# A change to a kernel

A Trainium2 kernel in Tile. Each change is traced through the code before it is run; then its result is given, and at the end why.

## The inputs

From the reference program:

~~~python
D_MODEL = 1024
BATCH = 1
SEQ = 1024
DEPTH = 2
MIX_WIDTH = D_MODEL
ATTN_WIDTH = MIX_WIDTH // 2
POOL_WIDTH = MIX_WIDTH - ATTN_WIDTH
HEAD_DIM = 64
N_HEADS = ATTN_WIDTH // HEAD_DIM
N_KV_HEADS = 2
GROUP = N_HEADS // N_KV_HEADS
KV_WIDTH = N_KV_HEADS * HEAD_DIM
WINDOW = 128
BLOCK = 128
ROT_DIM = HEAD_DIM // 4
ROPE_THETA = 500000.0
POOL_WINDOWS = (2, 4, 8, 16)
N_POOL_GROUPS = len(POOL_WINDOWS)
POOL_GROUP_WIDTH = POOL_WIDTH // N_POOL_GROUPS
IN_WIDTH = ATTN_WIDTH + 2 * KV_WIDTH + POOL_WIDTH
D_FF = ((int(np.ceil(8 * D_MODEL / 3)) + 255) // 256) * 256
N_MOD = 6
EPS = 1e-6
NEG_INF = -1e30
kernel_name = "hybrid_swa_sink_pool_swiglu_block"
_drawn_inputs = setup_inputs
def setup_inputs(seed: int = 0) -> dict:
    key = jax.random.key(seed)
    ks = jax.random.split(key, 20)
    f32 = jnp.float32
    def nrm(k, shape, scale):
        return jax.random.normal(k, shape, f32) * scale
    x = jax.random.normal(ks[0], (BATCH, SEQ, D_MODEL), f32)
    c = jax.random.normal(ks[1], (BATCH, D_MODEL), f32)
    offsets = jax.random.randint(ks[2], (BATCH, 1), 0, 4096, dtype=jnp.int32)
    positions = (offsets + jnp.arange(SEQ, dtype=jnp.int32)[None, :]).astype(jnp.int32)
    return {
        "x": x,
        "c": c,
        "positions": positions,
        "ada_w": nrm(ks[3], (DEPTH, D_MODEL, N_MOD * D_MODEL), D_MODEL ** -0.5),
        "ada_b": nrm(ks[4], (DEPTH, N_MOD * D_MODEL), 0.02),
        "w_in": nrm(ks[5], (DEPTH, D_MODEL, IN_WIDTH), D_MODEL ** -0.5),
        "b_in": nrm(ks[6], (DEPTH, IN_WIDTH), 0.02),
        "sinks": nrm(ks[7], (DEPTH, N_HEADS), 1.0),
        "pool_w": nrm(ks[8], (DEPTH, N_POOL_GROUPS, POOL_GROUP_WIDTH, POOL_GROUP_WIDTH), POOL_GROUP_WIDTH ** -0.5),
        "pool_scale": 1.0 + nrm(ks[9], (DEPTH, POOL_WIDTH), 0.1),
        "w_out": nrm(ks[10], (DEPTH, MIX_WIDTH, D_MODEL), MIX_WIDTH ** -0.5),
        "w_gate": nrm(ks[11], (DEPTH, D_MODEL, D_FF), D_MODEL ** -0.5),
        "w_up": nrm(ks[12], (DEPTH, D_MODEL, D_FF), D_MODEL ** -0.5),
        "w_down": nrm(ks[13], (DEPTH, D_FF, D_MODEL), D_FF ** -0.5),
        "g_pre_mix": 1.0 + nrm(ks[14], (DEPTH, D_MODEL), 0.02),
        "g_post_mix": 1.0 + nrm(ks[15], (DEPTH, D_MODEL), 0.02),
        "g_pre_ffn": 1.0 + nrm(ks[16], (DEPTH, D_MODEL), 0.02),
        "g_post_ffn": 1.0 + nrm(ks[17], (DEPTH, D_MODEL), 0.02),
    }
def setup_inputs(seed=0):
    import zlib
    import numpy as np
    out = dict(_drawn_inputs(seed))
    spreads = {}
    factors = {'b_in': 4.744,
     'sinks': 8.0,
     'g_pre_mix': 4.015,
     'g_post_mix': 3.755,
     'g_pre_ffn': 3.639,
     'g_post_ffn': 4.664}
    for name, (base, spread) in spreads.items():
        noise = np.random.default_rng([zlib.crc32(name.encode()), seed]).standard_normal(out[name].shape)
        drawn = base * np.exp(spread * noise) if base else spread * noise
        out[name] = __import__('jax').numpy.asarray(drawn.astype(out[name].dtype))
    for name, factor in factors.items():
        out[name] = (out[name] * factor).astype(out[name].dtype)
    return out
~~~

## The kernel

This version passes the check below. Parts that the changes do not touch are left out, as marked.

~~~python
import math
from contextlib import ExitStack
import numpy as np
import concourse.bass as bass
import concourse.tile as tile
from concourse import mybir
from concourse.masks import make_identity
from concourse._compat import with_exitstack
F32 = mybir.dt.float32
F32R = mybir.dt.float32r
BF16 = mybir.dt.bfloat16
I32 = mybir.dt.int32
AF = mybir.ActivationFunctionType
ALU = mybir.AluOpType
PSUM = bass.MemoryType.PSUM
DRAM = bass.MemoryType.DRAM
P = 128
S = 1024
D = 1024
DEPTH = 2
NH = 8
NKV = 2
GRP = NH // NKV
HD = 64
ATT = NH * HD
KVW = NKV * HD
QK = ATT + KVW
QKV = ATT + 2 * KVW
POOLW = D - ATT
INW = QKV + POOLW
DFF = 2816
NFF = DFF // P
NPAIR = NFF // 2
KD = D // P
T = 512
NT = T // P
NHALF = S // T
WINDOWS = (2, 4, 8, 16)
HALO = 16
UW = 576
EPS = 1e-6
THETA = 500000.0
ROT = HD // 4
RH = ROT // 2
NEG = -1e30
SCALE = HD ** -0.5
RSQRT_MAGIC = 1597463007.0
ROUND_MAGIC = 12582912.0
def two_pi_parts():
    parts, rest = [], 2.0 * math.pi
    for _ in range(6):
        step = 2.0 ** (math.floor(math.log2(rest)) - 5)
        part = math.floor(rest / step) * step
        parts.append(part)
        rest -= part
    parts.append(float(np.float32(rest)))
    return parts
# ... lines 58 to 80 left out
):
    nc = tc.nc
    const = ctx.enter_context(tc.tile_pool(name="const", bufs=1))
    small = ctx.enter_context(tc.tile_pool(name="small", bufs=1))
    sb = ctx.enter_context(tc.tile_pool(name="sb", bufs=1))
    ps = ctx.enter_context(tc.tile_pool(name="ps", bufs=1, space=PSUM))
    dr = ctx.enter_context(tc.tile_pool(name="dr", bufs=1, space=DRAM))
    SMALL = dict(junk=1, st=12, rs=8, ss=4, halo=8, rows=1, cols=2, colp=4, sk=2)
    SHARED = dict(hT=8, fn=4, raw=2, hi=3, lo=3, sa=2, sb=2, ar=2, ada=1, ph=3, G=1)
    REGIONS = dict(
        mix=dict(cfa=2, cfb=2, qkv=5, bqkv=1, uT=4, pt=2, vz=5, rt=1, qT=1, pth=2, pwh=1, pwl=1),
        up=dict(t2=8, t1=8, t3=8, b22=8, t4=8),
        down=dict(one_b21=1, two_b21=5, one_b12=1, two_b12=5, one_b22=1, two_b22=5, bh=5, bl=2),
    )
    now = {}
    def region(name):
        if "pool" in now:
            now.pop("pool").release()
        if name:
            now.update(name=name, pool=tc.alloc_tile_pool(name=name, bufs=1, reuse_waits="tile"))
    def t_(tag, shape, dt=F32):
        if tag in SMALL:
            return small.tile(shape, dt, tag=tag, name=tag, bufs=SMALL[tag])
        if tag in SHARED:
            return sb.tile(shape, dt, tag=tag, name=tag, bufs=SHARED[tag])
        return now["pool"].tile(shape, dt, tag=tag, name=tag, bufs=REGIONS[now["name"]][tag])
    WIDE = dict(raw=2048, hi=1024, lo=1024)
    def part(tag, n=512):
        tile_, used = now.get(tag, (None, WIDE[tag]))
        if used + n > WIDE[tag]:
            tile_, used = t_(tag, [P, WIDE[tag]], F32 if tag == "raw" else F32R), 0
        now[tag] = (tile_, used + n)
        return tile_[:, used : used + n]
    region("mix")
    def acc_bank():
        return ps.tile([P, 512], F32, tag="acc", name="acc", bufs=4)
    def msc_bank():
        return ps.tile([P, 512], F32, tag="msc", name="msc", bufs=3)
    eye = t_("G", [P, D])[:, :P]
    make_identity(nc, eye)
    NB = S // P
    pos_i = const.tile([P, NB], I32, name="pos_i")
    nc.gpsimd.dma_start(pos_i, positions[0].rearrange("(t p) -> p t", p=P))
    ones_r = const.tile([P, 1], F32R, name="ones_r")
    picks = const.tile([P, 7], F32R, name="picks")
    c_raw = const.tile([P, KD], F32, name="c_raw")
    c_act = const.tile([P, KD], F32, name="c_act")
    ident_r = const.tile([P, P], F32R, name="ident")
# ... lines 129 to 138 left out
    mask = const.tile([P, 2 * P], F32, name="mask")
# ... lines 140 to 149 left out
    tpos = const.tile([P, HALO], I32, name="tpos")
    nc.gpsimd.iota(tpos, pattern=[[1, HALO]], base=1, channel_multiplier=0)
    rcnt = const.tile([P, len(WINDOWS), HALO], F32, name="rcnt")
# ... lines 153 to 158 left out
    cos_t = const.tile([P, NB, RH], F32, name="cos_t")
    sin_t = const.tile([P, NB, RH], F32, name="sin_t")
    ang = t_("pt", [P, NB, RH])
    turns = t_("pt", [P, NB, RH])
    pos_f = const.tile([P, NB], F32, name="pos_f")
    inv_freq = (THETA ** (-np.arange(0, ROT, 2) / ROT)).astype(np.float32)
    def rotary_angles():
# ... lines 166 to 175 left out
        nc.vector.tensor_scalar(cos_t, cos_t, -1.0, math.pi / 2.0, op0=ALU.mult, op1=ALU.add)
        for g, w in enumerate(WINDOWS):
            nc.vector.tensor_scalar(rcnt[:, g, :], tpos, float(w), None, op0=ALU.min)
        nc.vector.reciprocal(rcnt, rcnt)
    def rotary_tables(prev):
        for table in (sin_t, cos_t):
            after(nc.scalar.activation(table, table, AF.Sin), prev)
    recent = {}
    def split(hi, lo, src):
        a = nc.scalar.activation(hi, src, AF.Copy)
        v = nc.vector.tensor_sub(lo, src, hi.bitcast(F32))
        for ins, prev in zip((a, v), recent.get("hold", ())):
            after(ins, prev)
        recent["cast"], recent["split"] = a, v
    def weight(*srcs):
        raw = part("raw")
        for psl, view, src in srcs:
            dst = raw[psl]
            if view:
                dst = dst.rearrange("p (a b) -> p a b", a=view)
            nc.sync.dma_start(dst, src)
        hi, lo = part("hi"), part("lo")
        split(hi, lo, raw)
        return hi, lo
    def after(ins, prev):
        tc.add_manual_dep(
            ins.ins, prev.ins.name,
            mybir.DependencyInfo(mybir.DependencyClass.NoSync, mybir.DependencyReason.DATA),
            reason="order on the same engine",
        )
    def one_ahead(makers):
        makers = iter(makers)
        held = [next(makers)()]
        def ask():
            now_ = held.pop()
            for make in makers:
                held.append(make())
                break
            return now_
        return ask
    ALLP = slice(0, P)
    tiles = [slice(t * P, (t + 1) * P) for t in range(NT)]
    def mm3(dst, lh, ll, rh, rl, first, last, prev=None):
        ins = nc.tensor.matmul(dst, lh, rh, start=first, stop=False)
        if prev is not None:
            after(ins, prev)
        nc.tensor.matmul(dst, lh, rl, start=False, stop=False)
        return nc.tensor.matmul(dst, ll, rh, start=False, stop=last)
# ... lines 224 to 231 left out
        for _ in range(3):
# ... lines 233 to 237 left out
    def ada_sum(l, n0, got, whole=False):
        src = ada_w[l].rearrange("(p j) n -> p j n", j=KD)
        acc, ws = None, []
        for j in range(0, KD + 2, 2):
            for i, w in enumerate(ws, j - 2):
                if i == 0:
                    acc = t_("ada", [P, 512])
# ... lines 245 to 263 left out
    NROW = 6 * KD + 2 * KD + 4 + 4
    def load_col_rows(l):
        rows = t_("rows", [P, P])[:NROW]
        r = 0
        for src, n in (
            (ada_b[l], 6 * KD), (g_pre_mix[l], KD), (g_pre_ffn[l], KD),
            (pool_scale[l], 4), (b_in[l, QKV:INW], 4),
        ):
            nc.sync.dma_start(rows[r : r + n, :], src.rearrange("(r p) -> r p", p=P))
            r += n
        return rows
    def cols_of(rows):
        bank = msc_bank()
        nc.tensor.transpose(bank[:, :NROW], rows, ident[:NROW, :NROW])
        cols = t_("cols", [P, NROW])
        nc.vector.tensor_copy(cols, bank[:, :NROW])
        return cols
    FIRST_BLOCKS = (
        (0, 1, ("cfa",), 4), (1, 1, ("cfa",), 4), (2, 2, ("cfb",) * 2, 4),
        (4, 2, ("sa", "sa", "sb", "sb"), 2), (6, 2, ("cfa",) * 2, 4),
    )
    def ada_first_load(b):
# ... lines 286 to 289 left out
        ws = []
        for i, tag in enumerate(tags):
            w = t_(tag, [P, nj, 2, cw])
            for j in range(0, nj, step):
                for m, part in enumerate((1, 0)):
                    c0 = part * D + k0 * P
                    nc.sync.dma_start(
# ... lines 297 to 300 left out
    def ada_first_sum(acc, ws, js):
        for j in js:
            c_ = c_act[:, j : j + 1]
            if j == 0:
                last = nc.vector.tensor_scalar(acc, ws[j], c_, None, op0=ALU.mult)
            else:
                last = nc.vector.scalar_tensor_tensor(acc, ws[j], c_, acc, op0=ALU.mult, op1=ALU.add)
            after(last, recent["summed"])
            recent["summed"] = last
        return last
    def ada_first_row(ws):
        bank = msc_bank()[0:1, : ws[0].shape[1]]
        for j in range(KD):
            nc.tensor.matmul(bank, c_act[:, j : j + 1], ws[j], start=j == 0, stop=j == KD - 1)
        row = t_("ar", [P, 512])[0:1, : ws[0].shape[1]]
        recent["row"] = nc.scalar.activation(row, bank, AF.Copy)
        return row
    def ada_first_ab(b, acc, cols, ab):
        k0, nk = FIRST_BLOCKS[b][:2]
        bank = msc_bank()
# ... lines 321 to 324 left out
        o = slice(k0, k0 + nk)
        for m, part in enumerate((1, 0)):
            nc.vector.tensor_add(
                ab[:, m, o], bank[:, nk * m : nk * (m + 1)], cols[:, part * KD + k0 : part * KD + k0 + nk]
            )
        ada_scale(ab, 0, o, cols)
    def ada_scale(ab, sub, o, cols):
        g0 = 6 * KD + sub * KD
        nc.vector.scalar_tensor_tensor(
            ab[:, 0, o], ab[:, 0, o], 1.0, cols[:, g0 + o.start : g0 + o.stop], op0=ALU.add, op1=ALU.mult
        )
    def ada_pair(l, sub, cols, ab):
        held = {}
        def close(r, hi, lo):
            if r == 0:
                held["bank"] = msc_bank()
            dst, pick = held["bank"][0:4, :], picks[:, 3 - r : 7 - r]
            nc.tensor.matmul(dst, pick, hi, start=r == 0, stop=False)
            nc.tensor.matmul(dst, pick, lo, start=False, stop=r == 3)
            if r < 3:
                return
            rows = t_("ar", [P, 512])[0:4]
            nc.scalar.activation(rows, dst, AF.Copy)
            bank = msc_bank()
            for i in range(4):
                nc.tensor.transpose(bank[:, 4 * i : 4 * i + 4], rows[:, i * P : (i + 1) * P], ident[0:4, 0:4])
            tv = bank[:, 0:16].rearrange("p (i m o) -> p m o i", i=4, m=2)
            for m in range(2):
                k0 = (3 * sub + 1 - m) * KD
                nc.vector.tensor_add(
                    ab[:, m, :].rearrange("p (o i) -> p o i", o=2), tv[:, m],
                    cols[:, k0 : k0 + KD].rearrange("p (o i) -> p o i", o=2),
                )
            ada_scale(ab, sub, slice(0, KD), cols)
        return [
            (l, (3 * sub + 1 - r // 2) * D + r % 2 * 512, lambda hi, lo, r=r: close(r, hi, lo))
            for r in range(4)
        ]
    def ada_columns(l, sub, cols, ab):
        def close(r, acc):
            bank = msc_bank()
            for i in range(4):
                nc.tensor.matmul(
                    bank[:, i : i + 1], acc[:, i * P : (i + 1) * P], ones[:, 0:1], start=True, stop=True
                )
            m, o = r // 2, slice(r % 2 * 4, r % 2 * 4 + 4)
            k0 = (3 * sub + 1 - m) * KD
            nc.vector.tensor_add(ab[:, m, o], bank[:, 0:4], cols[:, k0 + o.start : k0 + o.stop])
            if m == 0:
                ada_scale(ab, sub, o, cols)
        return [
            (l, (3 * sub + 1 - r // 2) * D + r % 2 * 512, lambda acc, r=r: close(r, acc), True)
            for r in range(4)
        ]
    gates = {}
    def ada_gate(l, sub):
        gates[l, sub] = row = dr.tile([1, D], F32, tag="gate", name="gate", bufs=2 * DEPTH)
        def close(half, hi, lo):
            n0 = (3 * sub + 2) * D + half * 512
            o = slice(half * 512, half * 512 + 512)
            gb = t_("ar", [P, 512])[0:1]
            gg = t_("ar", [P, 512])[0:1]
            nc.sync.dma_start(gb, ada_b[l : l + 1, n0 : n0 + 512])
            nc.sync.dma_start(gg, (g_post_ffn if sub else g_post_mix)[l : l + 1, o])
            bank = msc_bank()
            nc.tensor.matmul(bank[0:1, :], picks[:, 3:4], hi, start=True, stop=False)
            nc.tensor.matmul(bank[0:1, :], picks[:, 3:4], lo, start=False, stop=True)
            nc.vector.tensor_add(gb, bank[0:1, :], gb)
            nc.vector.tensor_mul(gb, gb, gg)
            nc.sync.dma_start(row[:, o], gb)
        return [
            (l, (3 * sub + 2) * D + half * 512, lambda hi, lo, half=half: close(half, hi, lo))
            for half in range(2)
        ]
    def load_gate(l, sub):
        G = t_("G", [P, D])
        nc.sync.dma_start(G, gates[l, sub].to_broadcast([P, D]))
        return G
    ADA = KD // 2 + 1
    def ada_stream(jobs):
        for l, n0, close, *whole in jobs:
            got = []
            yield from ada_sum(l, n0, got, *whole)
            close(*got)
    spill = {}
    for h in range(NHALF):
        spill[h] = x[0, h * T : (h + 1) * T, :]
    def square_sum(ss, t, i, src):
        junk = t_("junk", [P, 512], BF16)
        recent["square"] = nc.scalar.activation(
            junk, src, AF.Square, accum_out=ss[:, 2 * t + i : 2 * t + i + 1]
        )
    def inv_rms(ss):
        n = ss.shape[1] // 2
        sm = t_("rs", [P, 8])
        nc.vector.tensor_reduce(
            sm[:, :n], ss.rearrange("p (t i) -> p t i", i=2), axis=mybir.AxisListType.X, op=ALU.add
        )
        return rsqrt_mean(sm[:, :n], n)
    def square_sum_v(ss, t, i, src, junk):
        ins = nc.vector.tensor_tensor_reduce(
            out=junk, in0=src, in1=src, scale=1.0, scalar=0.0, op0=ALU.mult, op1=ALU.add,
            accum_out=ss[:, 2 * t + i : 2 * t + i + 1],
        )
        after(ins, ident_made)
    def stats(xs, ss, ts=range(NT), junk=None):
        for t in ts:
            for i in range(2):
                src = xs[t][:, i * 512 : (i + 1) * 512]
                if junk is not None and i == 0:
                    square_sum_v(ss, t, i, src, junk)
                else:
                    square_sum(ss, t, i, src)
        return inv_rms(ss) if ts[-1] == NT - 1 else None
    def normalise(xs, rstd, into=None, cs=slice(0, D), hold=None):
        xs = [xt[:, cs] for xt in xs]
        into = [xt[:, cs] for xt in into] if into else xs
        for t in range(NT):
            if t % 2 == 0:
                last = ins = nc.vector.tensor_scalar(into[t], xs[t], rstd[:, t : t + 1], None, op0=ALU.mult)
            else:
                recent["scaled"] = ins = nc.scalar.activation(into[t], xs[t], AF.Copy, scale=rstd[:, t : t + 1])
            if hold:
                after(ins, hold[1 - t % 2])
        return last
    def pre_norm_raw(k, ab, prev, xs, hf=None, bank=None):
        if bank is None:
            bank = transposed(k, prev, xs)
        hf = part("raw") if hf is None else hf
        scale, shift = ab[:, 0, k : k + 1], ab[:, 1, k : k + 1]
        nc.scalar.activation(hf, bank, AF.Identity, bias=shift, scale=scale)
        return hf
    def transposed(k, prev, xs):
        src = [xt[:, k * P : (k + 1) * P] for xt in xs]
        bank = msc_bank()
        for t in range(NT):
            ins = nc.tensor.transpose(bank[:, t * P : (t + 1) * P], src[t], ident)
            if prev is not None:
                after(ins, prev)
        return bank
    def pre_norm_piece(k, ab, prev, xs, keep=None, hf=None, bank=None):
        hf = pre_norm_raw(k, ab, prev, xs, hf, bank)
        if keep is not None:
            nc.sync.dma_start(keep, hf)
        both = t_("hT", [P, 2 * T], F32R)
        hi, lo = both[:, 0:T], both[:, T : 2 * T]
        split(hi, lo, hf)
        return hi, lo
    def wide_tiles(tag):
        xs = []
        for _ in range(NT // 2):
            big = t_(tag, [P, 4, T]).rearrange("p (t i) n -> p t (i n)", t=2)
            xs += [big[:, i, :] for i in range(2)]
        return xs
    def load_residual(h, tag="cfa"):
        xs = wide_tiles(tag)
        for t in range(NT):
            nc.sync.dma_start(xs[t], spill[h][t * P : (t + 1) * P, :])
        return xs
    def post_norm(h, fn, ss, xs):
        rstd = inv_rms(ss)
        yield
        new = dr.tile([T, D], F32, tag=f"x{h}", name=f"x{h}", bufs=2)
        sq = t_("rs", [P, 8])
        for t in range(NT):
            for i in range(2):
                cs = slice(i * 512, (i + 1) * 512)
                nc.vector.scalar_tensor_tensor(
                    fn[t][:, cs], fn[t][:, cs], rstd[:, t : t + 1], xs[t][:, cs], op0=ALU.mult, op1=ALU.add
                )
                square_sum(sq, t, i, fn[t][:, cs])
            nc.sync.dma_start(new[t * P : (t + 1) * P, :], fn[t])
            yield
        spill[h] = new
        normalise(fn, inv_rms(sq))
        yield
    def scaled_add(fn, rstd, G, xt):
        nc.vector.scalar_tensor_tensor(fn, fn, rstd, G, op0=ALU.mult, op1=ALU.mult)
        nc.vector.tensor_add(fn, fn, xt)
    def post_ffn(h, fn, ss, G, into=None):
        rstd = inv_rms(ss)
        new = dr.tile([T, D], F32, tag=f"x{h}", name=f"x{h}", bufs=2)
# ... lines 507 to 519 left out
        yield
    def inv_rms_ahead(s0, ahead):
        a, r, y, z = (t_("rs", [P, 8])[:, :1] for _ in range(4))
        nc.vector.scalar_tensor_tensor(a, s0, 1.0 / D, ahead, op0=ALU.mult, op1=ALU.add)
        nc.scalar.activation(r, a, AF.Sqrt)
        nc.vector.reciprocal(y, r)
        nc.vector.scalar_tensor_tensor(z, y, -0.5, a, op0=ALU.mult, op1=ALU.mult)
        nc.vector.tensor_mul(z, z, y)
        nc.vector.scalar_tensor_tensor(y, z, 1.5, y, op0=ALU.add, op1=ALU.mult)
        return y
    def finish(h, t, fn, ss, G, xt=None, ahead=None):
        rstd = inv_rms(ss[:, 2 * t : 2 * t + 2]) if xt is None else inv_rms_ahead(ss[:, 2 * t : 2 * t + 1], ahead)
        rows = slice(t * P, (t + 1) * P)
        for i in range(2):
# ... lines 534 to 543 left out
    def natural_proj(fn, left, wsrc, ss, G):
        K = len(left)
        lows = {}
        for nh in range(2):
# ... lines 548 to 563 left out
            for t in range(NT):
                square_sum(ss, t, nh, banks[t])
                nc.vector.tensor_mul(fn[t][:, cs], banks[t], G[:, cs])
    def run(stream, steps=0, *others):
        others = [[o, n, 0] for o, n in others]
        i = 0
        for _ in stream:
            i += 1
            for o in others:
                while o[2] * steps < o[1] * i:
                    o[2] += 1
                    next(o[0], None)
    def drain(stream):
        for _ in stream:
            pass
    vz_zero = const.tile([P, HD], F32, name="vz_zero")
# ... lines 580 to 582 left out
    def kv_rows(l, k):
        return weight(
            (ALLP, 2, w_in[l, k * P : (k + 2) * P, ATT:QKV].rearrange("(a p) n -> p a n", p=P))
        )
    def q_rows(l, k):
        return weight((ALLP, None, w_in[l, k * P : (k + 1) * P, 0:ATT]))
    def u_rows(l, k):
        return weight((ALLP, None, w_in[l, k * P : (k + 1) * P, QKV:INW]))
    def all_rows(rows, l, step=1):
        return [lambda k=k: rows(l, k) for k in range(0, KD, step)]
# ... lines 593 to 611 left out
    def q_pass(l, hT, par, qkvs, ask, first=None):
        banks = [acc_bank() for _ in range(NT)]
        for k in range(KD):
            wh, wl = ask()
            hi, lo = hT[k]
            for t in range(NT):
                mm3(banks[t], hi[:, tiles[t]], lo[:, tiles[t]], wh, wl, k == 0, k == KD - 1)
                if first and k == 0 and t == 1:
                    first()
            yield
        for t in range(NT):
            nc.vector.tensor_add(qkvs[t][:, 0:ATT], banks[t], par["bq"][:, 0:ATT])
    def u_pass(l, h, hT, cols, uts, piece_read, ask):
        banks = [acc_bank() for _ in range(4)]
        for k in range(KD):
# ... lines 627 to 632 left out
        for g in range(4):
            ut = t_("uT", [P, UW])[:, : HALO + T]
            c0 = 6 * KD + 2 * KD + 4 + g
            nc.scalar.activation(ut[:, HALO:], banks[g], AF.Identity, bias=cols[:, c0 : c0 + 1])
            if h == 0:
                nc.gpsimd.memset(ut[:, 0:HALO], 0.0)
# ... lines 639 to 658 left out
    def att_keys(blk, qkv):
# ... lines 660 to 669 left out
        hi, lo = stk[:, :, 0:4:3, :], stk[:, :, 1:3, :]
# ... lines 671 to 685 left out
        if blk + 1 < NB:
            nxt = t_("sa", [P, NKV * 2, 2 * P], F32R)
            nc.scalar.activation(nxt[:, :, 0:P], bv, AF.Copy)
            attn["k", blk + 1] = nxt
    def att_queries(n, qkv):
        stk = part("hi").rearrange("p (i o d) -> p i o d", i=GRP, o=2)
# ... lines 692 to 703 left out
    def att_seen(blk):
        return slice(0 if blk else P, 2 * P)
# ... lines 706 to 755 left out
    def att_values(blk, n, u, probs, cat, t):
        if n == 0 and u == 0:
            attn["pv"] = ps.tile([P, 512], F32, tag="pv", name="pv", bufs=1)
# ... lines 759 to 778 left out
    ATT_STEPS = NT * NKV * 4 + 3
    def attention(h, qkvs, nsink, cat):
        NG = NT * NKV
        prev, late = None, []
        def flush():
            while late:
                att_values(*late.pop(0))
# ... lines 786 to 813 left out
    POOL_STEPS = len(WINDOWS) + 1
    def pool_mix(l, h, uts, cols, cat):
        raw = part("raw")
        nc.sync.dma_start(raw.rearrange("p (g d) -> p g d", g=4), pool_w[l].rearrange("g c d -> c g d"))
        pwh, pwl = (t_(tag, [P, 512], F32R) for tag in ("pwh", "pwl"))
        split(pwh, pwl, raw)
        def mapped(g, hi, lo_):
            bank = msc_bank()
            sl = slice(g * P, (g + 1) * P)
            mm3(bank, pwh[:, sl], pwl[:, sl], hi, lo_, True, True)
            sc = cols[:, 8 * KD + g : 8 * KD + g + 1]
            nc.scalar.activation(cat[:, g, :], bank, AF.Copy, scale=sc)
        late = None
        for g, w in enumerate(WINDOWS):
            u = uts[g]
            cur, width = u, 1
            n = HALO + T
            while width < w:
                nxt = t_("pt", [P, UW])[:, : HALO + T]
                lo = 2 * width - 1
                nc.vector.tensor_add(nxt[:, lo:n], cur[:, lo:n], cur[:, lo - width : n - width])
                cur = nxt
                width *= 2
            pooled = t_("pt", [P, UW])[:, : HALO + T][:, :T]
# ... lines 838 to 852 left out
    def mix_out(l, cats, G):
        order = [*range(GRP, KD), *range(GRP)]
        left = [cats[k // 4][:, k % 4, :] for k in order]
        def wsrc(i, nh):
            k = order[i]
            cs = slice(nh * 512, (nh + 1) * 512)
            if k < GRP:
                return (
                    (slice(0, HD), None, w_out[l, k * HD : (k + 1) * HD, cs]),
                    (slice(HD, P), None, w_out[l, (GRP + k) * HD : (GRP + k + 1) * HD, cs]),
                )
            return ((ALLP, None, w_out[l, k * P : (k + 1) * P, cs]),)
        fn = [t_("fn", [P, D]) for _ in range(NT)]
        ss = t_("ss", [P, 8])
        return fn, ss, natural_proj(fn, left, wsrc, ss, G)
    HK = KD // 2
    B11, B12, B21, B22, T1, T2, T3, T4 = "b11", "b12", "b21", "b22", "t1", "t2", "t3", "t4"
    LEFTS = ("a11", "a12", "a22", "s1", "s2", "s3", "s4")
    def up_right():
        return {
            name: [
                [t_(name, [P, T], F32R) for _ in range(2)] for _ in range(HK)
            ]
            for name in (T2, T1, T3, B22, T4)
        }
# ... lines 878 to 890 left out
    def double(hi, lo, right):
        banks = [acc_bank() for _ in range(2)]
        for m, bank in enumerate(banks):
            for k in range(HK):
                sl = slice((m * HK + k) * P, (m * HK + k + 1) * P)
                mm3(bank, hi[:, sl], lo[:, sl], *right[k], k == 0, k == HK - 1)
        return banks
    def up_rows(w, l, kh, c0, c1):
        return w[l, kh * HK * P : (kh + 1) * HK * P, c0 * P : c1 * P].rearrange("(a p) n -> p a n", p=P)
    def halves_of(pair):
        return pair[:, 0:512], pair[:, 512:1024]
    def gated(dst, g, u):
        nc.scalar.activation(g, g, AF.Silu)
        nc.vector.tensor_mul(dst, g, u)
    def up_firsts(l, pairs, ops, kept, xs):
        jobs = [(p, kh) for p in pairs for kh in range(2)]
        def operand(p, kh):
            raw, hi, lo = part("raw", 1024), part("hi", 1024), part("lo", 1024)
            for half, w in zip(halves_of(raw), (w_gate, w_up)):
                nc.sync.dma_start(half.rearrange("p (a b) -> p a b", b=P), up_rows(w, l, kh, 2 * p, 2 * p + 1))
            split(hi, lo, raw)
            return hi, lo
        nxt = operand(*jobs[0])
        yield
        for i, (p, kh) in enumerate(jobs):
            left = nxt
            if i + 1 < len(jobs):
                nxt = operand(*jobs[i + 1])
            banks = double(*left, ops[(B11, B21)[kh]])
            if kh == 0:
# ... lines 921 to 933 left out
    def up_pair(l, p, ops, kept, xs):
        raws = [part("raw", 2048).rearrange("p (a b) -> p a b", b=2 * P) for _ in range(2)]
        for kh in range(2):
            for m, w in enumerate((w_gate, w_up)):
                recent["raw"] = nc.sync.dma_start(
                    raws[kh][:, m * HK : (m + 1) * HK, :], up_rows(w, l, kh, 2 * p, 2 * p + 2)
                )
        (a11, a21), (a12, a22) = ((r[:, :, 0:P], r[:, :, P : 2 * P]) for r in raws)
        X, C, U, E = (t_(tag, [P, D]) for tag in ("fn", "sa", "fn", "sb"))
# ... lines 943 to 946 left out
        def times(src, right):
            hi, lo = part("hi", 1024), part("lo", 1024)
            split(*(d.rearrange("p (a b) -> p a b", b=P) for d in (hi, lo)), src)
            return double(hi, lo, ops[right])
        def added(dst, banks, src):
            for m, bank in enumerate(banks):
                nc.vector.tensor_add(halves_of(dst)[m], bank, halves_of(src)[m])
        def keep(name, src):
            nc.sync.dma_start(kept[name][:, p, :], src)
# ... lines 956 to 998 left out
    DOWN_GROUPS = [(0, 1)] + [(p, p + 2) for p in range(1, NPAIR, 2)]
    def down_loads(l):
        wd = {name: [] for name in (B11, B21, B12, B22)}
        rows = w_down[l].rearrange("(q o p) n -> o p q n", o=2, p=P)
        def load(name, g):
            odd, dh = int(name[1]) - 1, int(name[2]) - 1
            p0, p1 = DOWN_GROUPS[g]
            tag = "hT" if name == B11 else ("one_" if p1 == 1 else "two_") + name
            w = t_(tag, [P, p1 - p0, 512])
            wd[name].append(w)
            return nc.sync.dma_start(w, rows[odd][:, p0:p1, dh * 512 : (dh + 1) * 512])
        return wd, load
    def left_of(a, p0, p1, c0, c1):
        n, w = p1 - p0, c1 - c0
        raw, lh, ll = (
            part(tag, 2 * w).rearrange("p (i n) -> p i n", n=w)[:, :n, :] for tag in ("raw", "hi", "lo")
        )
        nc.sync.dma_start(raw, a[:, p0:p1, c0:c1])
        split(lh, ll, raw)
        return lh, ll
    def down_prelude(wd, kept):
        left = left_of(kept["a11"], *DOWN_GROUPS[0], 0, T)
        right = t_("ph", [P, 512], F32R), t_("ph", [P, 512], F32R)
        split(*right, wd[B11][0][:, 0, :])
        return left, right
    def down(l, wd, load, kept, fn, ended, last, prelude):
        (c11, c12), (c21, c22) = [[[c[:, i * 512 : (i + 1) * 512] for c in fn[h]] for i in range(2)] for h in range(2)]
        b11, b21, b12, b22 = (wd[n] for n in (B11, B21, B12, B22))
        def combine(dst, a, b):
            def sums(g):
                nc.vector.tensor_sub(dst[g], a[g], b[g])
                return dst[g]
            return sums
        def add(dst, a, b):
            nc.vector.tensor_add(dst, a, b)
        def copy(dst, src):
            nc.scalar.activation(dst, src, AF.Copy)
        def e1(t, bank):
            copy(c21[t], bank)
        def e2(t, bank):
            add(c11[t], bank, c21[t])
        def e5(t, bank):
            copy(c22[t], bank)
        def e6(t, bank):
            add(c21[t], bank, c21[t])
            add(c22[t], c22[t], c21[t])
        def e3(t, bank):
            add(c12[t], bank, c22[t])
        def e7(t, bank):
            add(c22[t], bank, c22[t])
            add(c21[t], bank, c21[t])
        def e4(t, bank):
            add(c21[t], bank, c21[t])
        jobs = [
            ("p1", "a11", b11.__getitem__, e1), ("p2", "a12", b21.__getitem__, e2),
            ("p5", "s1", combine(b12, b12, b11), e5), ("p6", "s2", combine(b12, b22, b12), e6),
            ("p3", "s4", b22.__getitem__, e3), ("p7", "s3", combine(b22, b12, b11), e7),
            ("p4", "a22", None, e4),
        ]
        right4 = combine(b21, b21, b12)
        def products(name, g, lh, ll, rights, banks, ts, evict, t0=None):
            p0, p1 = DOWN_GROUPS[g]
            n = p1 - p0
            whole = g in (1, len(DOWN_GROUPS) - 1)
            for some in [range(n)] if whole else [(i,) for i in range(n)]:
                for t in ts:
                    sl = tiles[t - (ts[0] if t0 is None else t0)]
                    for i in some:
                        mm3(
                            banks[t], lh[:, i, sl], ll[:, i, sl], *rights[i],
                            p0 + i == 0, p0 + i == NPAIR - 1,
                        )
                    if p1 == NPAIR and some[-1] == n - 1:
                        evict(t, banks[t])
                        ended(name, t)
        ahead = {"p1": B21, "p2": B12, "p5": B22}
        count = [0]
        for name, a, right, evict in jobs[:-1]:
            banks = [acc_bank() for _ in range(NT)]
            for g, (p0, p1) in enumerate(DOWN_GROUPS):
                n = p1 - p0
                if name == "p1" and g == 0:
                    (lh, ll), *rights = prelude
                else:
                    lh, ll = left_of(kept[a], p0, p1, 0, T)
                    src = right(g)
                    rights = []
                for i in range(len(rights), n):
                    rights.append((t_("bh", [P, 512], F32R), t_("ph" if count[0] % 5 < 3 else "bl", [P, 512], F32R)))
                    count[0] += 1
                    split(*rights[i], src[:, i, :])
                if name in ahead:
                    load(ahead[name], g)
                if name == "p7":
                    right4(g)
                products(name, g, lh, ll, rights, banks, range(NT), evict)
                for _ in range(n):
                    yield
        name, a, _, evict = jobs[-1]
        kept4 = []
        for ts in ((0, 1), (2, 3)) if last else (range(NT),):
            banks = {t: acc_bank() for t in ts}
            final = []
            for g, (p0, p1) in enumerate(DOWN_GROUPS):
                n = p1 - p0
                lh, ll = left_of(kept[a], p0, p1, ts[0] * P, (ts[-1] + 1) * P)
                if len(kept4) == g:
                    tag = "one_" if p1 == 1 else "two_"
                    pair = [t_(tag + b, [P, n, 512], F32R) for b in (B12, B22)]
                    split(*pair, b21[g])
                    kept4.append([[r[:, i, :] for r in pair] for i in range(n)])
                if last and g >= len(DOWN_GROUPS) - 3:
                    final.append((g, lh, ll))
                else:
                    products(name, g, lh, ll, kept4[g], banks, ts, evict)
                for _ in range(n):
                    yield
            for t in ts:
                for g, lh, ll in final:
                    products(name, g, lh, ll, kept4[g], banks, (t,), evict, ts[0])
    state = {}
    def layer_cols(l, rows=None):
        return dict(cols=cols_of(rows or load_col_rows(l)), abm=t_("colp", [P, 2, KD]), abf=t_("colp", [P, 2, KD]))
    def layer_rows(l, d):
        bq = t_("bqkv", [P, QKV])
        eng = nc.sync
        eng.dma_start(bq, b_in[l : l + 1, 0:QKV].to_broadcast([P, QKV]))
        sk = t_("sk", [P, NH])
        eng.dma_start(sk, sinks[l : l + 1, :].to_broadcast([P, NH]))
        nc.vector.tensor_scalar(sk, sk, -1.0, None, op0=ALU.mult)
        d["bq"], d["nsink"] = bq, sk
    rows0 = load_col_rows(0)
    wss = [ada_first_load(0)]
    xs = x0
    hts = {0: []}
    qkvs0 = [t_("qkv", [P, QKV]) for _ in range(NT)]
    pv = ps.tile([P, 512], F32, tag="pv", name="pv", bufs=1)
    par = layer_cols(0, rows0)
    acc = ada_first_row(wss[0])
    rotary_angles()
    rstd = stats(xs, t_("rs", [P, 8]), junk=t_("pth", [P, 512]))
    FIRST_COLS = (slice(0, P), slice(P, 2 * P), slice(2 * P, D))
    scaled = normalise(xs, rstd, cs=FIRST_COLS[0], hold=(recent["row"], recent["hot"]))
    recent["hold"] = recent["square"], scaled
    ask_q = one_ahead(all_rows(q_rows, 0))
    recent.pop("hold")
    def first_pieces(b):
        k0, nk = FIRST_BLOCKS[b][:2]
        bank = transposed(k0, None, xs)
        ada_first_ab(b, acc, par["cols"], par["abm"])
        for k in range(k0, k0 + nk):
            hf = t_("uT", [P, UW])[:, :T]
            hts[0].append(pre_norm_piece(k, par["abm"], None, xs, None, hf, bank))
            bank = None
    wss.append(ada_first_load(1))
    first_pieces(0)
    acc = ada_first_row(wss[1])
    recent["hold"] = recent["cast"], recent["split"]
    rest = []
    recent["summed"] = recent["split"]
    def second_piece():
        first_pieces(1)
        rest.extend((recent["cast"], recent["split"]))
    queries0 = q_pass(0, hts[0], par, qkvs0, ask_q, second_piece)
    normalise(xs, rstd, cs=FIRST_COLS[1], hold=recent["hold"])
    keys0 = kv_pass(0, hts[0], par, qkvs0, one_ahead(all_rows(kv_rows, 0, 2)), (pv, msc_bank()))
    NB0 = len(FIRST_BLOCKS)
    sums = None
    for b in range(NB0):
        k0, nk = FIRST_BLOCKS[b][:2]
        if b + 1 < NB0:
            if b:
                acc = t_("ar", [P, 512])[:, : 2 * P * FIRST_BLOCKS[b + 1][1]]
        for i in range(nk):
            next(queries0)
            recent.pop("hold", None)
            if b == 0:
                normalise(xs, rstd, cs=FIRST_COLS[2], hold=rest)
            elif b + 1 < NB0:
                last = ada_first_sum(acc, wss[b + 1], range(KD * i // nk, KD * (i + 1) // nk))
            elif i == 0:
                sq1 = t_("rs", [P, 8])
                stats(xs1, sq1, range(NT // 2))
            else:
                rstd1 = stats(xs1, sq1, range(NT // 2, NT))
            if i:
                continue
            if b + 2 < NB0:
                wss.append(ada_first_load(b + 2))
            elif b + 2 == NB0:
                xs1 = load_residual(1, "cfb")
            else:
                layer_rows(0, par)
        if 0 < b < NB0 - 1:
            first_pieces(b + 1)
        if (k0 + nk) % 2 == 0:
            next(keys0)
    normalise(xs1, rstd1)
    rotary_tables(recent["cast"])
    def ada_jobs(l):
        return ada_stream(ada_gate(l, 0) + ada_pair(l, 1, par["cols"], par["abf"]))
    FIRST = (3, NPAIR - 3)
    for l in range(DEPTH):
        cols = par["cols"]
        if l:
            layer_rows(l, par)
        pieces = {}
        def piece_read(k, ins):
            pieces[k] = pre_norm_piece(k, par["abm"], ins, xs1)
        qkvs = {h: [] for h in range(NHALF)}
        uts = {h: [] for h in range(NHALF)}
        cats = {}
        qkvs[0] = [t_("qkv", [P, QKV]) for _ in range(NT)] if l else qkvs0
        def dense0():
            yield from q_pass(l, hts[0], par, qkvs[0], ask) if l else queries0
            yield from kv_pass(l, hts[0], par, qkvs[0], ask) if l else keys0
        ask = one_ahead(
            (all_rows(q_rows, l) + all_rows(kv_rows, l, 2) if l else [])
            + all_rows(u_rows, l) + all_rows(q_rows, l) + all_rows(kv_rows, l, 2)
        )
        side = ada_jobs(l)
        run(dense0(), 12 if l else 4, (side, 2 if l else 1))
        cats[0] = (t_("cfa", [P, 4, T]), t_("cfa", [P, 4, T]))
        qkvs[1] = [t_("qkv", [P, QKV]) for _ in range(NT)]
        att = attention(0, qkvs[0], par["nsink"], cats[0][0])
        def dense():
            yield from u_pass(l, 0, hts[0], cols, uts[0], piece_read, ask)
            yield from q_pass(l, pieces, par, qkvs[1], ask)
            yield from kv_pass(l, pieces, par, qkvs[1], ask)
        def pool0():
            for _ in range(KD):
                yield
            yield from pool_mix(l, 0, uts[0], cols, cats[0][1])
        run(dense(), 2 * KD + 4, (att, ATT_STEPS + 2), (pool0(), KD + POOL_STEPS), (side, 16))
        drain(att)
        cats[1] = (t_("cfb", [P, 4, T]), t_("cfb", [P, 4, T]))
        G = load_gate(l, 0)
        fn, ss, out0 = mix_out(l, cats[0], G)
        att = attention(1, qkvs[1], par["nsink"], cats[1][0])
        run(out0, 2 * KD, (side, 4 * ADA), (att, 16))
        drain(side)
        res0 = load_residual(0)
        kept0 = dr.tile([KD, P, T], F32, tag="h0", name="h0", bufs=DEPTH)
        hts0 = []
        def first_half():
            yield from post_norm(0, fn, ss, res0)
            for k in range(KD):
                hts0.append(pre_norm_piece(k, par["abf"], None, fn, kept0[k]))
                if k == KD - 3:
                    next(firsts[0])
                yield
        ops = {}
        kept = {
            n: dr.tile([P, NPAIR, 512], F32, tag=f"keep{n}", name=f"keep{n}", bufs=DEPTH) for n in LEFTS
        }
        firsts_x = dr.tile([sum(FIRST), P, 1024], F32, tag="firsts", name="firsts", bufs=DEPTH)
        firsts = [
            up_firsts(l, pairs, ops, kept, firsts_x)
            for pairs in (range(FIRST[0]), range(FIRST[0], sum(FIRST)))
        ]
        pre = first_half()
        ask1 = one_ahead(all_rows(u_rows, l))
        run(u_pass(l, 1, pieces, cols, uts[1], lambda k, ins: None, ask1), KD, (att, 10), (pre, NT + 2 + KD))
        pool = pool_mix(l, 1, uts[1], cols, cats[1][1])
        drain(pre)
        ops.update({B11: hts0[:HK], B21: hts0[HK:]})
        run(firsts[0], 2 * FIRST[0], (att, ATT_STEPS), (pool, POOL_STEPS))
        drain(att)
        drain(pool)
        xs = load_residual(1)
        fn, ss, out1 = mix_out(l, cats[1], G)
        for i, _ in enumerate(out1, 1):
            if i == 2 * KD:
                next(firsts[1])
        def second_norm():
            yield from post_norm(1, fn, ss, xs)
            region("up")
            ops.update(up_right())
            for k in range(HK):
                f0, f1 = (
                    pre_norm_raw(kk, par["abf"], None, fn, part_)
                    for kk, part_ in zip((k, k + HK), halves_of(t_("sa", [P, 2 * T])))
                )
                up_sums(k, f0, f1, kept0, ops)
                yield
        norm = second_norm()
        run(firsts[1], 2 * FIRST[1], (norm, NT + 2 + HK + 2))
        drain(norm)
        nxt, jobs = None, []
        if l + 1 < DEPTH:
            nxt = layer_cols(l + 1)
            jobs = ada_columns(l + 1, 0, nxt["cols"], nxt["abm"])
        side = ada_stream(ada_gate(l, 1))
        wd, load = down_loads(l)
        def ups():
            for p in range(NPAIR):
                for i, _ in enumerate(up_pair(l, p, ops, kept, firsts_x if p < sum(FIRST) else None)):
                    g = p - (NPAIR - len(DOWN_GROUPS))
                    if g >= 0 and i == 1:
                        after(load(B11, g), recent["raw"])
                    yield
        run(ups(), 5 * NPAIR + 2 * (NPAIR - sum(FIRST)), (side, 2 * ADA + 4))
        drain(side)
        G = load_gate(l, 1)
        side = ada_stream(jobs)
        prelude = down_prelude(wd, kept)
        region("down")
        fn = [[t_(tag, [P, D]) for _ in range(NT)] for tag in ("fn",)]
        fn.append([t_(tag, [P, D]) for tag in ("sa", "sa", "sb", "sb")])
        ss = [t_("ss", [P, 8]) for _ in range(NHALF)]
        tail, aheads = [], []
        def ended(name, t):
            if name == "p2":
                square_sum(ss[0], t, 0, fn[0][t][:, 0:512])
            elif name == "p3":
                square_sum(ss[0], t, 1, fn[0][t][:, 512:D])
            elif name == "p7":
                square_sum(ss[1], t, 1, fn[1][t][:, 512:D])
                if not nxt:
                    nc.vector.tensor_mul(fn[1][t][:, 512:D], fn[1][t][:, 512:D], G[:, 512:D])
                    ahead = t_("st", [P, 8])[:, :1]
                    nc.vector.tensor_scalar(
                        ahead, ss[1][:, 2 * t + 1 : 2 * t + 2], 1.0 / D, EPS, op0=ALU.mult, op1=ALU.add
                    )
                    aheads.append(ahead)
            elif name == "p4":
                square_sum(ss[1], t, 0, fn[1][t][:, 0:512])
                if not nxt:
                    nc.vector.tensor_mul(fn[1][t][:, 0:512], fn[1][t][:, 0:512], G[:, 0:512])
                    finish(1, t, fn[1], ss[1], G, tail[t], aheads[t])
        hts = {0: []}
        def between():
            for _ in range(5 * NPAIR):
                yield
            if not nxt:
                for t in range(NT):
                    xt = t_("hT", [P, D])
                    nc.sync.dma_start(xt, spill[1][t * P : (t + 1) * P, :])
                    tail.append(xt)
                    finish(0, t, fn[0], ss[0], G)
                    yield
                return
            yield from post_ffn(0, fn[0], ss[0], G)
            for k in range(KD):
                hts[0].append(pre_norm_piece(k, nxt["abm"], None, fn[0], None, t_("ada", [P, T])))
                yield
        run(
            down(l, wd, load, kept, fn, ended, not nxt, prelude), 7 * NPAIR,
            (between(), 7 * NPAIR), (side, 28),
        )
        if nxt:
            region("mix")
            xs1 = wide_tiles("cfb")
            drain(post_ffn(1, fn[1], ss[1], G, xs1))
            par = nxt
    region(None)
_INS = [
    "x", "c", "positions", "ada_w", "ada_b", "w_in", "b_in", "sinks", "pool_w", "pool_scale",
    "w_out", "w_gate", "w_up", "w_down", "g_pre_mix", "g_post_mix", "g_pre_ffn", "g_post_ffn",
]
_OUTS = [((1, S, D), "float32")]
def build(arrays):
    import concourse.bacc as _bacc
    nc = _bacc.Bacc("TRN2", target_bir_lowering=False, num_devices=1)
    args = []
    for name in _INS:
        a = arrays[f"in_{name}_dram"]
        args.append(
            nc.dram_tensor(f"in_{name}_dram", a.shape, mybir.dt.from_np(a.dtype), kind="ExternalInput").ap()
        )
    for i, (shape, dtype) in enumerate(_OUTS):
        dt = mybir.dt.from_np(np.dtype(dtype))
        args.append(nc.dram_tensor(f"out_{i}_dram", shape, dt, kind="ExternalOutput").ap())
    with tile.TileContext(nc) as tc:
        hybrid_decoder_kernel(tc, *args)
    return nc
def kernel(**inputs):
    from concourse.bass_utils import run_bass_kernel_spmd as _run
    arrays = {f"in_{name}_dram": np.ascontiguousarray(inputs[name]) for name in _INS}
    nc = build(arrays)
    r = _run(nc, [arrays], core_ids=[0])
    return r.results[0]["out_0_dram"]
~~~

## The check

Each version is built for the chip and then run in the instruction-level simulator with its race detector on. The run must end, and the outputs must be finite and agree with the reference within bounds. A version can fail by a data race, a semaphore race, a deadlock, NaN or inf, wrong values, a read of memory that it has not written, or a refusal by the build. The simulator fills memory that was never written with NaN and refuses most reads of bytes that still belong to an earlier tile. Tile gives a tile its slot at its first write; tiles of one tag take their slots in the order in which the code first writes them, while other ready work may be reordered; a deadlock over slots is found when the kernel is built.

## Change 1, to the kernel above

~~~diff
--- before.py
+++ after.py
@@ -1196,6 +1196,8 @@
     normalise(xs1, rstd1)
     rotary_tables(recent["cast"])
     def ada_jobs(l):
+        if l:
+            return iter(())
         return ada_stream(ada_gate(l, 0) + ada_pair(l, 1, par["cols"], par["abf"]))
     FIRST = (3, NPAIR - 3)
     for l in range(DEPTH):
@@ -1267,9 +1269,16 @@
         drain(pool)
         xs = load_residual(1)
         fn, ss, out1 = mix_out(l, cats[1], G)
-        for i, _ in enumerate(out1, 1):
-            if i == 2 * KD:
-                next(firsts[1])
+        nxt, ahead = None, iter(())
+        if l + 1 < DEPTH:
+            nxt = layer_cols(l + 1)
+            ahead = ada_stream(ada_gate(l + 1, 0) + ada_columns(l + 1, 1, nxt["cols"], nxt["abf"]))
+        def out1_ahead():
+            for i, _ in enumerate(out1, 1):
+                if i == 2 * KD:
+                    next(firsts[1])
+                yield
+        run(out1_ahead(), 2 * KD, (ahead, 3 * ADA))
         def second_norm():
             yield from post_norm(1, fn, ss, xs)
             region("up")
@@ -1284,11 +1293,11 @@
         norm = second_norm()
         run(firsts[1], 2 * FIRST[1], (norm, NT + 2 + HK + 2))
         drain(norm)
-        nxt, jobs = None, []
-        if l + 1 < DEPTH:
-            nxt = layer_cols(l + 1)
-            jobs = ada_columns(l + 1, 0, nxt["cols"], nxt["abm"])
-        side = ada_stream(ada_gate(l, 1))
+        jobs = ada_columns(l + 1, 0, nxt["cols"], nxt["abm"]) if nxt else []
+        def ups_side():
+            yield from ada_stream(ada_gate(l, 1))
+            yield from ahead
+        side = ups_side()
         wd, load = down_loads(l)
         def ups():
             for p in range(NPAIR):
@@ -1297,7 +1306,7 @@
                     if g >= 0 and i == 1:
                         after(load(B11, g), recent["raw"])
                     yield
-        run(ups(), 5 * NPAIR + 2 * (NPAIR - sum(FIRST)), (side, 2 * ADA + 4))
+        run(ups(), 5 * NPAIR + 2 * (NPAIR - sum(FIRST)), (side, (5 if nxt else 2) * ADA + 4))
         drain(side)
         G = load_gate(l, 1)
         side = ada_stream(jobs)
~~~

### Trace

1. Hunks, in order.
   - Hunk 1: `ada_jobs(l)` returns `iter(())` for l = 1, so layer 1 no longer sums gate (1,0) or its `abf`.
   - Hunk 2: `nxt = layer_cols(l + 1)` moves before the `out1` run (tags `rows`, `cols`, `colp`, one `msc` bank). A new stream `ahead` holds `ada_gate(l + 1, 0)` and `ada_columns(l + 1, 1, ...)`, and is run for `3 * ADA` steps beside `out1` (tags `ada`, `ar`, `msc`, `gate`, parts of `hi` and `lo`).
   - Hunk 3: `jobs` is built from `nxt`. `ups_side` runs `ada_gate(l, 1)` first and the rest of `ahead` after it.
   - Hunk 4: the step budget of that side rises to `(5 if nxt else 2) * ADA + 4`.

2. Are layer 1's values still produced before they are read? `load_gate(1, 0)` reads `gates[1, 0]`, and `ada_gate(1, 0)` is now called in layer 0, which stores the DRAM tile under that key. `abf` of layer 1 comes from `ada_columns(1, 1, nxt["cols"], nxt["abf"])`, and `par = nxt` hands it on. `drain(side)` after the `ups` run finishes `ahead` before layer 1 begins in code order. Both have writers under the right names.

3. Does `ada_columns` with sub = 1 write what `ada_pair` wrote? For r = 0 the column start is `(3 + 1 - 0) * D` = 4D, m = 0, o = 0..4, `k0 = 4 * KD`. For r = 3 it is 3D + 512, m = 1, o = 4..8, `k0 = 3 * KD`. `ada_scale(ab, 1, o, cols)` takes `g0 = 7 * KD`, where `load_col_rows` puts `g_pre_ffn`. That is the scale and shift of the second sub-block, so the indices agree.

4. Slots of the columns. `cols` has 2 slots: layer 0 and layer 1. `colp` has 4: `abm` and `abf` of both layers. `rows` has 1, and the old rows were last read by the transpose in `cols_of(rows0)`, issued long before. `gate` has `bufs=2 * DEPTH` = 4, for the four DRAM tiles (0,0), (1,0), (0,1), (1,1). No reuse occurs, and both writes of (1,0) come in code before those of (0,1), so the changed order of the gates is harmless.

5. Name clashes. `ahead` is also a name in `ended` and `down`, but both assign it locally. The `ahead` that `ups_side` reads is the loop's variable, and it is consumed by `drain(side)` in the same trip. For l = 1 it is an empty iterator, and `next(o[0], None)` in `run` tolerates that, as does `drain`.

6. How far does `ahead` get beside `out1`? `run(out1_ahead(), 2 * KD, (ahead, 3 * ADA))`: the inner loop holds while `o[2] * 16 < 15 * i`. At i = 1 one step, at i = 8 eight steps in all (8 * 16 = 128 is not below 120), at i = 16 fifteen. `out1` is taken to give 16 yields, as `if i == 2 * KD` expects; part of `natural_proj` is left out. So `ahead` is advanced 15 times and then left.

7. Where does step 15 stop? The loop `for j in range(0, KD + 2, 2)` has j = 0, 2, 4, 6, 8, five trips, and `ADA = KD // 2 + 1` is 5, so a job appears to yield five times. The yield itself is among the left-out lines. Steps 1 to 5 are gate half 0. Step 6 runs its `close` and begins half 1. Step 11 runs the second `close` and begins column job r = 0. Step 15 is the last yield of r = 0. In `ada_stream`, `close(*got)` stands after `yield from ada_sum(...)`, so the `close` of r = 0 has not been traced. It will be traced at step 16 of `ahead`.
   With only four yields per job, step 15 would instead be the third of column job r = 1, past j = 2, where `acc = t_("ada", [P, 512])` opens. A job is open under either count.

8. What does the open job hold? Its `acc` has tag `ada`, and `SHARED` gives `ada=1`: one slot. With `whole=True`, the job's `close(r, acc)` reads a tile through `acc[:, i * P : (i + 1) * P]` as the stationary operand of four matmuls. The end of `ada_sum` is left out. The name and the 512 columns say the tile passed is the `ada` accumulator itself; the printed lines do not show whether it is first copied elsewhere.

9. Who asks for `ada` next? `second_norm` and `up_firsts` do not name it in their printed lines. Then `side = ups_side()` begins with `yield from ada_stream(ada_gate(l, 1))`. Its first `ada_sum`, at j = 2, i = 0, executes `acc = t_("ada", [P, 512])` and writes it. The single slot is still held by the r = 0 accumulator, whose readers are traced only after both jobs of `ada_gate(0, 1)`, when `yield from ahead` resumes.

10. Can reordering rescue this, with the r = 0 matmuls issued early? Their inputs, the old `acc` and `ones`, are ready. Their output is `bank = msc_bank()`, tag `msc` with 3 slots, and tiles of one tag are first written in code order. The two banks of the `ada_gate(0, 1)` closes come before it in code. Those are written by `nc.tensor.matmul(bank[0:1, :], picks[:, 3:4], hi, ...)`, whose `hi` derives from the new `acc`.
    The cycle is: the new `acc` needs the `ada` slot; the slot needs the r = 0 matmuls; these need their `msc` bank's turn; that turn needs the gate's bank; the gate's bank needs the new `acc`. Three free `msc` slots do not help, since order blocks it, not room.

11. Did the earlier code avoid this? It had one stream at a time: `side` was drained before `ada_stream(ada_gate(l, 1))` was made, and that was drained before `ada_stream(jobs)`. Every `acc` was closed before the next opened. The other `ada` user, `pre_norm_piece(..., t_("ada", [P, T]))`, sits after 55 yields of `between` and the steps of `post_ffn`. The columns side needs 21 steps at 28 per 77, so its last `close` comes at trip 58. Four fused blocks of `post_ffn` are partly left out, but that region is not changed. Suspending `ahead` across another stream is new.

12. Remaining places. The budget of 29 steps for `ups_side` covers 10 of the gate and 15 or 16 of the rest, and `drain(side)` takes any remainder. The `ones` and `picks` operands are constants written at the start. `region("up")` does not touch `ada`, `ar` or `cols`, which live in `sb` and `small`. `ar` has 2 slots, used by each gate close in full before the next, so it adds nothing.

13. Weighing. Names, indices and the other slot counts hold. The one fault is the column job left open at step 15 while `ada_gate(0, 1)` asks for the only `ada` slot. It does not depend on the input or on a lucky schedule, and would be met during the build as a slot cycle. The doubt rests on the unseen tail of `ada_sum`: a copy of the whole accumulator to another tag before its last yield would break the cycle. The forecast is a deadlock.

Verdict before the run: it deadlocks (chance of passing: 14 in 100).

### Result

The version deadlocked.

~~~text
DeadlockException: Deadlock detected!
Tile ar_5178 (needed by I-5179, InstDMACopy from kernel.py::255) is waiting for a slot of tag 'ar' (without tag= or offset=, a tile's tag is its name) of pool 'sb' (bufs=2); all of that tag's slots are held by ar_5137, ar_5139.
Tile ada_5175 (needed by I-5176, InstTensorScalarPtr from kernel.py::245) is waiting for a slot of tag 'ada' (without tag= or offset=, a tile's tag is its name) of pool 'sb' (bufs=1); all of that tag's slots are held by ada_4145.
Tile hi_7550 (needed by I-7553, InstActivation from kernel.py::185) is waiting for a slot of tag 'hi' (without tag= or offset=, a tile's tag is its name) of pool 'sb' (bufs=3); all of that tag's slots are held by hi_7419, hi_7464, hi_7511.
Tile bh_7559 (needed by I-7561, InstActivation from kernel.py::185) is waiting for a slot of tag 'bh' (without tag= or offset=, a tile's tag is its name) of pool 'down' (bufs=5); all of that tag's slots are held by bh_7469, bh_7473, bh_7516, bh_7520, bh_7555.
Tile raw_7688 (needed by I-7691, InstDMACopy from kernel.py::1016) is waiting for a slot of tag 'raw' (without tag= or offset=, a tile's tag is its name) of pool 'sb' (bufs=2); all of that tag's slots are held by raw_7510, raw_7595.
If the tiles on a line above must be live at the same time, raise bufs= for their tag or give some of them another tag.
  line 1387, in kernel: nc = build(arrays)
  line 1381, in build: with tile.TileContext(nc) as tc:
~~~

## Trying a fix

Steps 6 to 10 found it: `ada_4145` is the suspended column job's accumulator, and `ada_5175` is the next stream's, refused the only `ada` slot. `ar_5178` and the others follow. Stopping one step later would strand `ar` loads, so the stream needs splitting at a job boundary and draining.

~~~diff
--- before.py
+++ after.py
@@ -1270,8 +1270,9 @@
         xs = load_residual(1)
         fn, ss, out1 = mix_out(l, cats[1], G)
-        nxt, ahead = None, iter(())
+        nxt, early = None, []
         if l + 1 < DEPTH:
             nxt = layer_cols(l + 1)
-            ahead = ada_stream(ada_gate(l + 1, 0) + ada_columns(l + 1, 1, nxt["cols"], nxt["abf"]))
+            early = ada_gate(l + 1, 0) + ada_columns(l + 1, 1, nxt["cols"], nxt["abf"])
+        ahead = ada_stream(early[:3])
         def out1_ahead():
             for i, _ in enumerate(out1, 1):
@@ -1280,4 +1281,5 @@
                 yield
         run(out1_ahead(), 2 * KD, (ahead, 3 * ADA))
+        drain(ahead)
         def second_norm():
             yield from post_norm(1, fn, ss, xs)
@@ -1297,5 +1299,5 @@
         def ups_side():
             yield from ada_stream(ada_gate(l, 1))
-            yield from ahead
+            yield from ada_stream(early[3:])
         side = ups_side()
         wd, load = down_loads(l)
~~~

Two gate halves and column job r = 0 now end, closes included, before `second_norm`; the other three column jobs start after `ada_gate(l, 1)` has closed. No job spans another, so one `ada` slot and two `ar` slots suffice. The budget of 29 covers 25 job steps. The remaining risk is a slot cycle beside `out1` or in `ups` that the first deadlock hid; the same mixing beside `out0` speaks against it. Chance of passing: 87 in 100.

The patched version passed the check.

The run confirms that ending each job before the next stream asks for `ada` removes the deadlock; the patched version was not run on a chip. "Stopping one step later would strand `ar` loads" and the 25 steps are guesses at left-out lines of `ada_sum`. The patch cures the fault for the check and keeps all the moved work. It gives up only having a job left half done across `second_norm`.

## Why change 1 failed

The deciding rule comes from the check's text, the code and the message: a slot is free only when its holder's readers have run, and tiles of one tag are first written in code order. Before the change, every job was closed before the next stream was made: by `drain(side)`, or for the columns side by its 28 steps beside `down`. The link through `msc` stays likely, since the message does not name that tag.

On a chip. The build stops while the instructions are being ordered, so no program exists and nothing reaches a chip.

The trace in hindsight. Steps 7 to 10 decided it. The result settles step 13's doubt: the slot was not freed by a copy. The patched version's pass agrees with this, since it changes only where the jobs end and resume.

Step 11 is false in "at trip 58": the 21st step needs 20 * 77 = 1540 below 28 * i, so trip 56. Step 12's reason on `ar`, "used by each gate close in full before the next, so it adds nothing", leaves out a user: the message shows a DMA at kernel.py::255, likely in `ada_sum`, asking for `ar` with both slots held. That wait follows from the stuck sum and does not start the cycle. Step 1 lists "parts of `hi` and `lo`" for `ahead`: no printed line shows that, and the message speaks against it, since `hi` tiles as late as `hi_7511` held slots while the gate's sum was stuck.

Steps 6 to 8 rested on left-out lines of `natural_proj` and `ada_sum`.

To carry over. When a generator that holds a tile is advanced a fixed number of steps and then parked, count where it stops. Check whether the code traced before it resumes can need more slots of that tag than are left, and whether the parked tile's remaining readers must come after that code.
